# A change to a kernel

A Trainium2 kernel in raw Bass. Each change is traced through the code before it is run; then its result is given, and at the end why.

## The inputs

From the reference program:

~~~python
D_MODEL = 1024
BATCH = 1
SEQ = 512
DEPTH = 1
DEC_BATCH = 1
DEC_SEQ = 64
PAST_LEN = 1024
CHUNK = 64
N_Q_HEADS = 8
N_KV_HEADS = 2
GQA = N_Q_HEADS // N_KV_HEADS
HEAD_DIM = 64
WINDOW = 128
WINDOW_BLOCKS = WINDOW // CHUNK
BAND = (WINDOW_BLOCKS + 1) * CHUNK
ATT_CACHE = min(WINDOW, PAST_LEN)
ROPE_DIM = HEAD_DIM // 4
ROPE_THETA = 500000.0
ATT_WIDTH = N_Q_HEADS * HEAD_DIM
KV_WIDTH = N_KV_HEADS * HEAD_DIM
SSM_GROUP = 16
SSM_WIDTH = D_MODEL // 2
N_SSM_GROUPS = SSM_WIDTH // SSM_GROUP
SSM_STATE = 64
MIX_WIDTH = ATT_WIDTH + SSM_WIDTH
IN_WIDTH = ATT_WIDTH + 2 * KV_WIDTH + SSM_WIDTH
N_MEM = 256
CA_HEADS = 4
CA_HEAD_DIM = 128
CA_WIDTH = CA_HEADS * CA_HEAD_DIM
N_EXPERT_GROUPS = 4
EXPERTS_PER_GROUP = 8
N_EXPERTS = N_EXPERT_GROUPS * EXPERTS_PER_GROUP
TOP_K = 2
D_EXPERT = 512
MOE_BLOCK = 256
EPS = 1e-6
NEG = -1e30
F32 = jnp.float32
kernel_name = 'hymba_style_streaming_swa_s5_hmoe_step'
~~~

The reference program's inputs, by name, type and shape:

~~~text
x_prompt: float32 [1, 512, 1024]
x_sample: float32 [1, 64, 1024]
cache_attn_k: float32 [1, 1, 128, 2, 64]
cache_attn_v: float32 [1, 1, 128, 2, 64]
state_ssm_re: float32 [1, 1, 32, 64]
state_ssm_im: float32 [1, 1, 32, 64]
cache_mem_k: float32 [1, 1, 256, 4, 128]
cache_mem_v: float32 [1, 1, 256, 4, 128]
mem_prompt: float32 [1, 256, 1024]
norm_mix: float32 [1, 1024]
w_in: float32 [1, 1024, 1280]
q_norm: float32 [1, 64]
k_norm: float32 [1, 64]
attn_sink: float32 [1, 8]
ssm_lambda_re: float32 [1, 32, 64]
ssm_lambda_im: float32 [1, 32, 64]
ssm_log_dt: float32 [1, 32]
ssm_b_re: float32 [1, 32, 64, 16]
ssm_b_im: float32 [1, 32, 64, 16]
ssm_c_re: float32 [1, 32, 16, 64]
ssm_c_im: float32 [1, 32, 16, 64]
ssm_d: float32 [1, 32, 16]
ssm_w_glu: float32 [1, 32, 16, 16]
ssm_b_glu: float32 [1, 32, 16]
norm_attn_out: float32 [1, 512]
norm_ssm_out: float32 [1, 512]
w_out: float32 [1, 1024, 1024]
norm_cross: float32 [1, 1024]
norm_mem: float32 [1, 1024]
w_cq: float32 [1, 1024, 512]
w_ck: float32 [1, 1024, 512]
w_cv: float32 [1, 1024, 512]
cq_norm: float32 [1, 128]
ck_norm: float32 [1, 128]
w_co: float32 [1, 512, 1024]
norm_ffn: float32 [1, 1024]
w_router_group: float32 [1, 1024, 4]
b_router_group: float32 [1, 4]
w_router_expert: float32 [1, 1024, 32]
b_router_expert: float32 [1, 32]
w_e_gate: float32 [1, 32, 1024, 512]
w_e_up: float32 [1, 32, 1024, 512]
w_e_down: float32 [1, 32, 512, 1024]
~~~

## The kernel

This version passes the check below. Parts that the changes do not touch are left out, as marked.

~~~python
import math
import numpy as np
DM, SEQ, DEC, PAST = 1024, 512, 64, 1024
NTOK = SEQ + DEC
P = 128
T = 5
HD, NQ, NKV = 64, 8, 2
ROPE = 16
NG, SG, SN = 32, 16, 64
NPAIR = NG // 2
L = 8
NCH_P, NCH_S = SEQ // L, DEC // L
NCH = NCH_P + NCH_S
# ... lines 14 to 20 left out
ROWS = [P, P, P, P, DEC]
TOK0 = [0, 128, 256, 384, 512]
# ... lines 23 to 31 stand in the diff
       'ssm_d', 'ssm_w_glu', 'ssm_b_glu', 'norm_attn_out', 'norm_ssm_out', 'w_out', 'norm_cross',
       'norm_mem', 'w_cq', 'w_ck', 'w_cv', 'cq_norm', 'ck_norm', 'w_co', 'norm_ffn', 'w_router_group',
       'b_router_group', 'w_router_expert', 'b_router_expert', 'w_e_gate', 'w_e_up', 'w_e_down']
OUTS = [('y_prompt', (1, SEQ, DM)), ('y_sample', (1, DEC, DM)),
# ... lines 36 to 38 left out
        ('attn_k_sample', (1, 1, DEC, 2, 64)), ('attn_v_sample', (1, 1, DEC, 2, 64)),
        ('ssm_re_sample', (1, 1, NG, SN)), ('ssm_im_sample', (1, 1, NG, SN))]
def constants():
    ident = np.eye(P, dtype=np.float32)
    tri = np.triu(np.ones((P, P), np.float32), 1)
    inv = 500000.0 ** (-np.arange(0, ROPE, 2, dtype=np.float32) / ROPE)
    rope = np.zeros((P, T, 2, 16), np.float32)
    for t in range(T):
        pos = (TOK0[t] + np.arange(P)) if t < 4 else (PAST + np.arange(P))
        ang = (pos.astype(np.float32)[:, None] * inv[None, :].astype(np.float32)).astype(np.float32)
        c, s = np.cos(ang), np.sin(ang)
        rope[:, t, 0] = np.concatenate([c, c], 1)
        rope[:, t, 1] = np.concatenate([-s, s], 1)
    mask = np.zeros((P, P + 2 * P), np.float32)
    for b in (0, 64):
        mask[b, 0:64] = 1.0
        mask[b + 1, 64:128] = 1.0
        mask[b, P + 192:P + 256] = -1e30
        mask[b + 1, P:P + 64] = -1e30
    row = np.concatenate([np.arange(4, 0, -1), np.arange(8, 0, -1), 64 * np.arange(1, 9),
                          64 * np.arange(NEXP), 64 * (31 - np.arange(NEXP)), np.arange(N_OVF)])
    row = np.broadcast_to(row.astype(np.float32)[None], (P, row.size))
    return {'c_ident': ident, 'c_tri': tri, 'c_rope': rope.reshape(P, -1), 'c_mask': mask,
            'c_row': np.ascontiguousarray(row)}
CONSTS = constants()
def build(nc, A):
# ... lines 65 to 70 left out
    with ExitStack() as ctx:
# ... lines 72 to 89 left out
        xT = view(wide, 0, 8, NTOK)
# ... lines 91 to 93 left out
        w_in = view(slot[0], 0, 8, 1280)
        usb = view(slot[0], 10240, 512)
# ... lines 96 to 99 left out
        uc = view(slot[0], 0, 8, 512)
        yc = uc
        ucg = view(slot[0], 6400, NG, P)
# ... lines 103 to 113 left out
        w_cq = view(slot[0], 4096, 8, 512)
        w_co = view(slot[0], 8192, 4, DM)
        WB = view(slot[1], 0, 2, NPAIR, P)
        GLU = view(slot[1], 0, NG, P)
        Wt = view(slot[1], 4096, 2, NPAIR, P)
        M = view(slot[1], 8192, NG, P)
# ... lines 120 to 148 left out
        x1T = view(wide, 0, 8, P)
        qc = view(wide, 1024, 512)
# ... lines 151 to 153 left out
        oT = view(wide, 4096, 4, P)
# ... lines 155 to 174 left out
        gqk = sb("gqk", [P, 2, 64])
        gcol = sb("gcol", [P, 42])
        sinkr = sb("sinkr", [P, 2, 8])
        tiny = sb("tiny", [P, 192])
        ssm_s = sb("ssm_s", [P, 24, NPAIR])
# ... lines 180 to 186 left out
        mixT = xT
        g_mix, g_cross, g_mem = gcol[:, 0:8], gcol[:, 8:16], gcol[:, 16:24]
        g_ao, g_so, g_cq = gcol[:, 24:28], gcol[:, 28:32], gcol[:, 32:33]
        g_ffn = gcol[:, 34:42]
        bank = [ctx.enter_context(nc.psum_tensor(f"bank{b}", [P, 512], F32)) for b in range(8)]
# ... lines 192 to 202 left out
        S = {n: sem(n) for n in names}
        block = ctx.enter_context(nc.Block())
        @block.sync
        def _(sp):
# ... lines 207 to 220 left out
            for t in range(T):
                r = ROWS[t]
                sp.wait_ge(S['u_sent'], t + 1)
# ... lines 224 to 229 left out
            sp.wait_ge(S['proj_ps'], T)
            ld(uc[0:NCH, :, :], u_dram.rearrange("(c s) n -> c s n", s=L), 'uc_ld')
            sp.wait_ge(S['qk_ready'], 5)
# ... lines 233 to 239 stand in the diff
                       Kt[32 * r:32 * r + 16, :, :, 0:P - s * SG].rearrange("p g a n -> p (g a) n"), 'm_ready')
            sp.wait_ge(S['b_ps'], 6)
            ld(w_out_a[:, :, :], A['w_out'][0, 0:512, :].rearrange("(p k) n -> p k n", k=4), 'ld_wout')
            sp.wait_ge(S['cleared'], 1)
            for h in range(4):
                cols = slice(256 * h, 256 * h + 256)
                ld(slots_in[0:24 * P, cols].rearrange("(b p) n -> p b n", p=P),
                   zero[:, :].unsqueeze(1).to_broadcast([P, 24, 256]), 'zero_done')
# ... lines 248 to 332 left out
        def _(pool):
# ... lines 334 to 356 left out
            e = lambda z: z.unsqueeze(3).to_broadcast(shp)
            f = lambda z: z.unsqueeze(2).to_broadcast(shp)
            V4 = [V[:, i].rearrange("p a (n m) -> p a n m", m=SG) for i in range(2)]
            t4 = pooltmp.rearrange("p (a n m) -> p a n m", a=NPAIR, n=9)
            tt(t4, e(powj[:, 1]), f(CT[:, 1]), ALU.mult)
            tt(V4[0], e(powj[:, 0]), f(CT[:, 0]), ALU.mult)
            tt(V4[0], V4[0], t4, ALU.add)
            tt(t4, e(powj[:, 1]), f(CT[:, 0]), ALU.mult)
# ... lines 365 to 370 stand in the diff
            link(pool.tensor_copy(ES, SN_))
            def square():
# ... lines 373 to 395 left out
            for i in range(2):
# ... lines 397 to 405 stand in the diff
                   A['ssm_w_glu'][0].rearrange("g p q -> p g q"), 'ld_glu')
# ... lines 407 to 423 left out
            for c in range(2):
                pool.indirect_dma_start(
                    out=slots_in, out_offset=bass.IndirectOffsetOnAxis(ap=idx[0:DEC, 5 * c + 4:5 * c + 5], axis=0),
                    in_=h3[4][0:DEC, :], in_offset=None).then_inc(S['sc_done0'], 16)
            pool.wait_ge(S['sc_done0'], 64)
            pool.wait_ge(S['sc_done1'], 96)
            def load_x(b, j, waited):
                if waited is not None:
                    pool.wait_ge(S['xgt_ps'], waited)
                    pool.nop()
                pool.dma_start(xg[j][0:CAP, :], slots_in[bass.ds(b * CAP, CAP), :]).then_inc(S[f'xg_ld{j}'], 16)
# ... lines 435 to 440 left out
            load_x(0, 0, None)
# ... lines 442 to 451 stand in the diff
            pool.wait_ge(S['y_out1'], 32 * 16)
# ... lines 453 to 469 left out
        def _(pe):
            def tr(out, in_, n, s=None):
                i = pe.transpose(out, in_, ident[0:n, 0:n])
                if s:
                    i.then_inc(S[s], 1)
                return i
# ... lines 476 to 483 left out
            def c_transposes(a):
# ... lines 485 to 487 left out
                else:
                    pe.wait_ge(S['c_sb'], 1)
# ... lines 490 to 492 left out
            def x_transposes(t):
                r = ROWS[t]
                pe.wait_ge(S[f'ld_x{t}'], 16)
                xv = x[:, t, :].rearrange("p (q k) -> p k q", k=8)
                for h in range(2):
                    if t:
                        pe.wait_ge(S['xt_sb'], 2 * (t - 1) + h + 1)
                    for k in range(4):
                        m = tr(bank[h][:, r * k:r * k + r], xv[0:r, 4 * h + k, :], r)
                    m.then_inc(S['xt_ps'], 1)
            def project(t):
                r = ROWS[t]
# ... lines 505 to 518 stand in the diff
                    pe.wait_ge(S['qk_ready'], n + 1)
                    if n:
                        pe.wait_ge(S['qkt_sb'], n)
                    for i in range(4):
                        tr(bank[5][:, P * i:P * i + r], qk[0:r, P * i:P * i + P], r)
                else:
                    r = P
# ... lines 526 to 549 stand in the diff
                    for pr in range(NPAIR):
                        a, r = divmod(pr, 4)
                        out = bank[7][32 * r:32 * r + 16, P * a:P * a + P]
                        pe.matmul(out, Bb[rows, 0, pr, :], V[rows, 0, pr, 0:P], start=True, stop=False)
                        m = pe.matmul(out, Bb[rows, 1, pr, :], V[rows, 1, pr, 0:P], start=False, stop=True)
                    m.then_inc(S['k_ps'], 1)
            def ssm_bank(u):
# ... lines 557 to 563 stand in the diff
                        pe.wait_ge(S['u_sb'], u - 1)
                    for o in range(lo, hi):
                        g = 2 * (o % 16) + o // 16
                        m = tr(ssm_bank(u)[:, (o - lo) * NCH:(o - lo + 1) * NCH],
                               ucg[0:NCH, g, :], NCH)
                    m.then_inc(S['u_ps'], 1)
            def b_matmuls():
                pe.wait_ge(S['u_sb'], 6)
                for u, (lo, hi) in enumerate(UNITS):
                    if u >= 2:
                        pe.wait_ge(S['b_sb'], u - 1)
                    for o in range(lo, hi):
                        a, pr = divmod(o, NPAIR)
# ... lines 577 to 582 left out
            def y_matmuls():
# ... lines 584 to 586 left out
                for u, (lo, hi) in enumerate(UNITS):
                    if u >= 2:
                        pe.wait_ge(S['y_sb'], u - 1)
                    for o in range(lo, hi):
                        g2, pr = divmod(o, NPAIR)
# ... lines 592 to 626 left out
            def my_transposes():
                for u in range(8):
# ... lines 629 to 634 left out
                    for i in range(4):
                        m = tr(ssm_bank(u)[:, NCH * i:NCH * i + NCH], yc[0:NCH, 4 * th + i, P * k:P * k + P], NCH)
                    m.then_inc(S['my_ps'], 1)
# ... lines 638 to 645 stand in the diff
                    par, kv = divmod(b, 2)
                    rows = slice(64 * par, 64 * par + 64)
                    if i:
                        pe.wait_ge(S['pt_sb'], 4 * (i - 1) + b + 1)
                    if i < 4:
                        for s in range(2):
                            pe.matmul(bank[b][:, 256 * s:256 * s + w], maskb[rows, 0:P],
                                      maskb[rows, P + 256 - w:P + 256], start=s == 0, stop=False, skip_group_check=True)
                    for s in range(2):
                        m = pe.matmul(bank[b][0:r, 256 * s:256 * s + w], qT[rows, 2 * kv + s, TOK0[i]:TOK0[i] + r],
                                      kT[rows, kv, k0:k0 + w], start=i == 4 and s == 0, stop=s == 1,
                                      skip_group_check=True)
                m.then_inc(S['s_ps'], 1)
# ... lines 659 to 682 left out
            def att_transposes(i):
# ... lines 684 to 686 left out
                for k in range(4):
                    m = tr(bank[5][:, r * k:r * k + r], av[0:r, k, :], r)
                m.then_inc(S['at_ps'], 1)
            def out_attention(t):
                r = ROWS[t]
                if t == 0:
                    pe.wait_ge(S['ld_wout'], 16)
# ... lines 694 to 700 stand in the diff
                r = ROWS[t]
# ... lines 702 to 705 left out
                if t >= 2:
# ... lines 707 to 713 stand in the diff
                if a == 0:
# ... lines 715 to 717 left out
                for h in range(2):
                    for k in range(4):
                        m = tr(bank[2 * a + h][:, P * k:P * k + P], mxv[:, 4 * h + k, :], P)
# ... lines 721 to 743 left out
            def cross_q(t):
# ... lines 745 to 750 left out
                for h in range(2):
                    for k in range(4):
                        m = tr(bank[h][:, r * k:r * k + r], xv[0:r, 4 * h + k, :], r)
                    m.then_inc(S['xt_ps'], 1)
                pe.wait_ge(S['ld_wcq'], 16)
# ... lines 756 to 762 stand in the diff
                pe.wait_ge(S['cqn'], t + 1)
# ... lines 764 to 766 left out
                for h in range(CAH):
                    m = tr(bank[3][:, P * h:P * h + r], qc[0:r, P * h:P * h + P], r)
# ... lines 769 to 775 left out
            def cross_out(t):
# ... lines 777 to 794 left out
                pe.wait_ge(S['co_sb'], t + 1)
# ... lines 796 to 802 stand in the diff
                r = ROWS[t]
# ... lines 804 to 807 left out
                for h in range(2):
                    for k in range(4):
                        m = tr(bank[2 + h][:, r * k:r * k + r], xv[0:r, 4 * h + k, :], r)
# ... lines 811 to 817 left out
            def counts():
                pe.wait_ge(S['oh_ready'], 1)
# ... lines 820 to 848 stand in the diff
            att_transposes(0)
            out_attention(0)
            att_out(1)
            scores(2)
# ... lines 853 to 966 left out
        def _(act):
            def cp(out, in_, s, **kw):
                return act.activation(out, in_, ACT.Identity if kw else ACT.Copy, **kw).then_inc(S[s], 1)
# ... lines 970 to 979 left out
            for a, n in ((0, 'ssm_c_re'), (1, 'ssm_c_im')):
                for d in range(2):
# ... lines 982 to 999 stand in the diff
                act.wait_ge(S['rms'], 1)
# ... lines 1001 to 1007 stand in the diff
                if t == 4:
                    act.wait_ge(S['kout'], 32)
                act.activation(qk[0:r, 0:512], bank[2][0:r, :], ACT.Identity, scale=rt_)
                act.activation(qk[0:r, 512:640], bank[3][0:r, 0:128], ACT.Identity, scale=rt_).then_inc(S['proj_sb'], 1)
            def qkt_evac(n):
                act.wait_ge(S['qk_ps'], n + 1)
                if n < 5:
                    r = ROWS[n]
                    act.activation(qT[:, :, TOK0[n]:TOK0[n] + r],
                                   bank[5][:, :].rearrange("p (a b) -> p a b", a=4)[:, :, 0:r], ACT.Copy)
                    kc = KCOL[n]
# ... lines 1019 to 1039 stand in the diff
                for r in range(4):
# ... lines 1041 to 1055 stand in the diff
                    act.activation(dst[:, lo * NCH:hi * NCH], bank[6 + u % 2][:, 0:(hi - lo) * NCH], ACT.Copy).then_inc(S[s], 1)
            def att_exp(i):
# ... lines 1058 to 1066 left out
            def pt_evac(i):
# ... lines 1068 to 1070 left out
                for b in range(4):
# ... lines 1072 to 1075 left out
                    if i == 4:
                        act.activation(PT[:, 4 * b:4 * b + 4:2, 0:r], ps[:, 0:4:2, 0:r], ACT.Copy)
                        act.activation(PT[0:64, 4 * b + 1:4 * b + 4:2, 0:r], ps[0:64, 1:4:2, 0:r], ACT.Copy
                                       ).then_inc(S['pt_sb'], 1)
                    elif i == 0:
                        act.activation(PT[:, 4 * b:4 * b + 4:2, 0:r], ps[:, 0:4:2, 0:r], ACT.Copy).then_inc(S['pt_sb'], 1)
                    else:
                        act.activation(PT[:, 4 * b:4 * b + 4, :], ps, ACT.Copy).then_inc(S['pt_sb'], 1)
            def att_squares(i):
# ... lines 1085 to 1093 stand in the diff
            att_exp(1)
            pt_evac(1)
# ... lines 1096 to 1103 left out
            act.activation(finrow[0:16, :], bank[6][0:16, :], ACT.Copy).then_inc(S['fin_sb'], 1)
            act.wait_ge(S['z_sb'], 6)
            act.activation(Z, Z, ACT.Tanh, scale=0.5).then_inc(S['ssm_act'], 1)
# ... lines 1107 to 1128 left out
            for u in range(8):
# ... lines 1130 to 1132 left out
                act.activation(dst, bank[6 + u % 2][:, 0:4 * NCH].rearrange("p (t c) -> p c t", t=4), ACT.Identity,
                               scale=g_so[:, k:k + 1]).then_inc(S['my_sb'], 1)
            act.wait_ge(S['rms'], 2)
            for a in range(2):
                act.wait_ge(S['mk_ps'], a + 1)
                act.activation(mkt[a], bank[4 + a][:, :], ACT.Identity, scale=tiny[:, 68 + a:69 + a]).then_inc(S['mk_sb'], 1)
# ... lines 1139 to 1144 left out
            def mkT_evac(n):
# ... lines 1146 to 1148 left out
                act.activation(mkT[:, :, P * n:P * n + P], bank[4 + n % 2][:, :].rearrange("p (a b) -> p a b", a=4),
                               ACT.Copy).then_inc(S['mkT_sb'], 1)
# ... lines 1151 to 1156 left out
            for a in range(2):
                act.wait_ge(S['mv_ps'], a + 1)
                act.activation(mv[:, a, :], bank[6 + a][:, :], ACT.Identity, scale=tiny[:, 68 + a:69 + a]).then_inc(S['mv_sb'], 1)
            mkT_evac(2)
            mkT_evac(3)
            def cross_q(t):
                r = ROWS[t]
# ... lines 1164 to 1170 stand in the diff
                act.activation(qcT[:, :, 0:r], bank[3][:, :].rearrange("p (a b) -> p a b", a=4)[:, :, 0:r], ACT.Identity,
                               scale=gcol[:, 33:34]).then_inc(S['cqT_sb'], 1)
# ... lines 1173 to 1211 left out
            act.wait_ge(S['rms'], 4)
            for t in range(4):
                act.activation(h3[t], x[:, t, :], ACT.Identity, scale=tiny[:, 85 + t:86 + t]).then_inc(S['h3a'], 1)
            act.wait_ge(S['asked'], 2)
            act.activation(rt[:, RT_EG:RT_EG + 20], rt[:, RT_EG:RT_EG + 20], ACT.Exp).then_inc(S['answered'], 1)
            act.wait_ge(S['asked'], 3)
            act.activation(rt[:, RT_D:RT_D + 5], rt[:, RT_D:RT_D + 5], ACT.Exp).then_inc(S['answered'], 1)
            def expert(jj, b):
                act.wait_ge(S['xgt_ps'], b + 1)
                act.activation(xgT[jj].rearrange("p a b -> p (a b)"), bank[jj][:, :], ACT.Copy).then_inc(S['xgt_sb'], 1)
# ... lines 1222 to 1224 left out
                act.activation(act1, bank[2 + jj][:, 0:256], ACT.Tanh, scale=0.5).then_inc(S['silu'], 1)
# ... lines 1226 to 1228 left out
                act.activation(hT.rearrange("p a b -> p (a b)"), bank[4][:, 0:256], ACT.Copy).then_inc(S['ht_sb'], 1)
            act.wait_ge(S['slots_ready'], 1)
            act.wait_ge(S['sc_done0'], 32)
            act.activation(h3[4][0:DEC, :], x[0:DEC, 4, :], ACT.Identity, scale=tiny[0:DEC, 89:90]).then_inc(S['h3a'], 1)
# ... lines 1233 to 1241 left out
            with act.Fori(0, N_OVF - 1) as k:
                with act.If(novf > k + 1):
                    act.wait_ge(S['xgt_ps'], k + 34)
                    act.activation(xgT[0].rearrange("p a b -> p (a b)"), bank[0][:, :], ACT.Copy).then_inc(S['xgt_sb'], 1)
                    act.wait_ge(S['gu_used'], k + 34)
                    act.wait_ge(S['hact_ready'], k + 33)
                    act.activation(act1, bank[2][:, 0:256], ACT.Tanh, scale=0.5).then_inc(S['silu'], 1)
                    act.wait_ge(S['ht_ps'], k + 34)
                    act.wait_ge(S['dn_used'], k + 33)
                    act.activation(hT.rearrange("p a b -> p (a b)"), bank[4][:, 0:256], ACT.Copy).then_inc(S['ht_sb'], 1)
# ... lines 1252 to 1263 left out
        def _(v):
# ... lines 1265 to 1275 left out
            def rsqrt(out, in_, scale, rows, n, s=None):
                a, y, t_ = rs_v[0:rows, 0:n], rs_y[0:rows, 0:n], rs_t[0:rows, 0:n]
                ts(a, in_, scale, EPS, ALU.mult, ALU.add)
                ts(y.bitcast(I32), a.bitcast(I32), -0.5, 1597463007.0, ALU.mult, ALU.add)
                for i in range(3):
                    stt(t_, y, -0.5, y, ALU.mult, ALU.mult)
                    tt(t_, t_, a, ALU.mult)
                    if i < 2 or s is None:
# ... lines 1284 to 1293 stand in the diff
            link(v.tensor_copy(smrow[0:32, 768:896].rearrange("p (a b) -> p a b", a=8),
# ... lines 1295 to 1300 stand in the diff
            v.tensor_copy(g_so, bank[7][:, 192:196]).then_inc(S['sm'], 1)
            def constants():
                v.wait_ge(S['ld_const'], 16 * 12)
                link(v.tensor_copy(trib[:, 0:P], trif))
                v.memset(trib[:, P:2 * P], 1.0)
                link(v.tensor_copy(maskb[:, :], maskf[:, :]))
                ts(gqk[:, 0, :], gqk[:, 0, :], HD ** -0.5, None, ALU.mult)
                ts(gcol[:, 33:34], gcol[:, 32:33], CAD ** -0.5, None, ALU.mult)
                link(v.tensor_copy(sinkr[:, 1, :].rearrange("p (a b) -> p a b", a=2),
                                   sinkr[:, 0, :].rearrange("p (b a) -> p a b", a=2)))
                v.nop().then_inc(S['cst'], 1)
# ... lines 1312 to 1315 left out
            def ssm_scalars():
# ... lines 1317 to 1335 left out
                v.tensor_scalar(COSA, W2, -1.0, math.pi / 2, ALU.mult, ALU.add).then_inc(S['asked'], 1)
# ... lines 1337 to 1350 left out
                v.wait_ge(S['answered'], 1)
# ... lines 1352 to 1384 left out
                v.wait_ge(S['c_sb'], 2)
# ... lines 1386 to 1399 left out
            def c_evac(a):
# ... lines 1401 to 1404 left out
                v.tensor_scalar(CT[64:128, a], ps[64:128, :, 1, :], f_, None, ALU.mult).then_inc(S['c_sb'], 1)
            def ssm_wb():
                shp = [P, NPAIR, L, SG]
                e = lambda z: z.unsqueeze(3).to_broadcast(shp)
                f = lambda z: z.unsqueeze(2).to_broadcast(shp)
                o4 = [WB[:, i].rearrange("p a (n m) -> p a n m", m=SG) for i in range(2)]
                t4 = wbtmp.rearrange("p (a n m) -> p a n m", a=NPAIR, n=L)
                tt(t4, e(powr[:, 1]), f(Bb[:, 1]), ALU.mult)
                tt(o4[0], e(powr[:, 0]), f(Bb[:, 0]), ALU.mult)
                tt(o4[0], o4[0], t4, ALU.subtract)
# ... lines 1415 to 1430 stand in the diff
                tt(sq[0:r, :], qk[0:r, :], qk[0:r, :], ALU.mult)
                link(v.tensor_reduce(tiny[0:r, 90:100], sq[0:r, :].rearrange("p (a b) -> p a b", a=10), AX.X, ALU.add))
                rsqrt(tiny[0:r, 100:110], tiny[0:r, 90:100], 1.0 / HD, r, 10)
                q3 = qk[0:r, :].rearrange("p (a b) -> p a b", a=10)
                s3 = sq[0:r, :].rearrange("p (a b) -> p a b", a=10)
                tt(s3, q3, tiny[0:r, 100:110].unsqueeze(2).to_broadcast([r, 10, HD]), ALU.mult)
                v.tensor_tensor(q3[:, 0:8], s3[:, 0:8], gqk[0:r, 0:1, :].to_broadcast([r, 8, HD]), ALU.mult)
                tt(q3[:, 8:10], s3[:, 8:10], gqk[0:r, 1:2, :].to_broadcast([r, 2, HD]), ALU.mult)
                cc = rope[0:r, t, 0:1, :].to_broadcast([r, 10, 16])
                s_lo = rope[0:r, t, 1:2, 0:8].to_broadcast([r, 10, 8])
                s_hi = rope[0:r, t, 1:2, 8:16].to_broadcast([r, 10, 8])
# ... lines 1442 to 1444 left out
                tt(s3[:, :, 0:16], q3[:, :, 0:16], cc, ALU.mult)
# ... lines 1446 to 1465 stand in the diff
            qk_norm(4)
            v.wait_ge(S['uc_ld'], 16)
            v.tensor_copy(ucg[0:NCH].rearrange("p (g b) (s q) -> p b g s q", b=2, q=SG)[:, 0],
                          uc[0:NCH].rearrange("p s (g b q) -> p b g s q", b=2, q=SG)[:, 0]).then_inc(S['ucg'], 1)
            Br, Bi = Bst[:, 0], Bst[:, 1]
            fl = lambda z: z.rearrange("p a b -> p (a b)")
            Tc, Ts, Brf, Bif = fl(Trot[:, 0]), fl(Trot[:, 1]), fl(Br), fl(Bi)
# ... lines 1473 to 1479 stand in the diff
                    tt(W2, mi, b_, ALU.mult)
# ... lines 1481 to 1513 left out
            def z_add():
                bv = Db[:, 1, :].rearrange("p (a g) -> p g a", g=2)
                for u, (lo, hi) in enumerate(UNITS):
# ... lines 1517 to 1519 left out
                    v.tensor_tensor(Z[:, lo * NCH:hi * NCH].rearrange("p (a c) -> p a c", a=n),
                                    bank[6 + u % 2][:, 0:n * NCH].rearrange("p (a c) -> p a c", a=n),
                                    bv[:, g2, a0:a0 + n].unsqueeze(2).to_broadcast([P, n, NCH]), ALU.add).then_inc(S['z_sb'], 1)
# ... lines 1523 to 1565 left out
            def att_T(i):
                r = ROWS[i]
                v.wait_ge(S['at_ps'], i + 1)
                v.tensor_tensor(mixT[:, 0:4, TOK0[i]:TOK0[i] + r],
                                bank[5][:, 0:4 * r].rearrange("p (a b) -> p a b", a=4),
                                g_ao.unsqueeze(2).to_broadcast([P, 4, r]), ALU.mult).then_inc(S['at_sb'], 1)
            def x1_add(n):
                half, t = divmod(n, T)
                b = 4 if half == 0 else 2 * (t % 2)
                r = ROWS[t]
# ... lines 1576 to 1582 stand in the diff
            att_denominator(0)
# ... lines 1584 to 1628 left out
            def mk_norm(a):
# ... lines 1630 to 1638 left out
                v.tensor_tensor(mk3, ms3, gck[:, :].unsqueeze(1).to_broadcast([P, CAH, CAD]), ALU.mult).then_inc(S['mkn'], 1)
# ... lines 1640 to 1646 left out
            def cross_x(t):
                r = ROWS[t]
                for h in range(2):
                    v.wait_ge(S['xt_ps'], 2 * (T + t) + h + 1)
                    v.tensor_tensor(x1T[:, 4 * h:4 * h + 4, 0:r], bank[h][:, 0:4 * r].rearrange("p (a b) -> p a b", a=4),
                                    g_cross[:, 4 * h:4 * h + 4].unsqueeze(2).to_broadcast([P, 4, r]), ALU.mult
                                    ).then_inc(S['xt_sb'], 1)
            def cross_q(t):
                r = ROWS[t]
                v.wait_ge(S['cq_sb'], t + 1)
# ... lines 1657 to 1671 left out
            def cross_p(t):
# ... lines 1673 to 1675 left out
                v.tensor_tensor(cP[0:r], cP[0:r], tiny[0:r, 176:180].unsqueeze(2).to_broadcast([r, CAH, 256]), ALU.mult
                                ).then_inc(S['cpn'], 1)
            def x2_add(t):
                r = ROWS[t]
# ... lines 1680 to 1686 stand in the diff
            for t in range(T):
# ... lines 1688 to 1694 left out
            def route():
# ... lines 1696 to 1723 left out
                v.tensor_tensor(eg, lg, bc(gm.unsqueeze(2), T, 4), ALU.subtract).then_inc(S['asked'], 1)
                v.wait_ge(S['answered'], 2)
# ... lines 1726 to 1736 left out
                v.tensor_tensor(d, m2, m1, ALU.subtract).then_inc(S['asked'], 1)
                v.wait_ge(S['answered'], 3)
# ... lines 1739 to 1792 left out
            v.wait_ge(S['rms'], 4)
# ... lines 1794 to 1851 left out
~~~

## The check

Each version is built for the chip and then run in the instruction-level simulator with its race detector on. The run must end, and the outputs must be finite and agree with the reference within bounds. A version can fail by a data race, a semaphore race, a deadlock, NaN or inf, wrong values, a read of memory that it has not written, or a refusal by the build. The simulator fills memory that was never written with NaN and refuses most reads of bytes that still belong to an earlier tile. The race detector takes semaphore waits and drains, with what follows from them, as order. Queue order serves between TensorE's matmuls and transposes, except in the row-tile case below; on another engine it does not order a compute instruction's write after an earlier compute instruction's read, whatever the distance. It also counts as data races, when nothing orders them, two engines on one PSUM bank and 32-partition quadrant, reads included; two matmuls from different row tiles of one tiling mode into one bank and quadrant; and two Pool instructions in which different Q7 cores both read or both write the same 16 partitions, the cores being counted from each operand's start partition. A wait on an engine's compute instruction covers its earlier compute instructions. Most reads of SBUF or PSUM bytes last written under another tensor's name are refused, padding included.

## Change 1, to the kernel above

~~~diff
--- before.py
+++ after.py
@@ -23,9 +23,12 @@
 KCOL = [0, 128, 256, 384, 640]
 VIDX = [0, 1, 2, 3, 5]
 PHYS = [1, 2, 0]
+UROWS = [slice(0, P)] * 4 + [slice(DEC, P)]
 UNITS = [(0, 7), (7, 14), (14, 16), (16, 23), (23, 30), (30, 32)]
 MAGIC = 12582912.0
 RT_EG, RT_D, RT_G1, RT_G2 = 185, 470, 480, 485
+def half_rows(t, h):
+    return slice(0, P) if t < 4 else slice(DEC * h, DEC * h + DEC)
 INS = ['x_prompt', 'x_sample', 'cache_attn_k', 'cache_attn_v', 'state_ssm_re', 'state_ssm_im',
        'cache_mem_k', 'cache_mem_v', 'mem_prompt', 'norm_mix', 'w_in', 'q_norm', 'k_norm', 'attn_sink',
        'ssm_lambda_re', 'ssm_lambda_im', 'ssm_log_dt', 'ssm_b_re', 'ssm_b_im', 'ssm_c_re', 'ssm_c_im',
@@ -233,7 +236,7 @@
             ld(A['attn_k_sample'][0, 0].rearrange("s h d -> s (h d)"), qk[0:DEC, 512:640], 'kout')
             ld(A['attn_v_sample'][0, 0].rearrange("s h d -> s (h d)"), vt[0:DEC, 5, :], 'kout')
             sp.wait_ge(S['k_sb'], 2)
-            sp.wait_ge(S['ssm_made'], 3)
+            sp.wait_ge(S['ssm_made'], 2)
             for s in range(L):
                 for r in range(4):
                     ld(M[s * SG:s * SG + SG, 8 * r:8 * r + 8, s * SG:P],
@@ -365,6 +368,9 @@
             tt(V4[1], e(powj[:, 0]), f(CT[:, 1]), ALU.mult)
             pool.tensor_tensor(V4[1], V4[1], t4, ALU.subtract).then_inc(S['ssm_made'], 1)
             pool.wait_ge(S['ssm_made'], 1)
+            pool.wait_ge(S['wb_ready'], 1)
+            pool.wait_ge(S['cst'], 1)
+            pool.memset(M.rearrange("p a b -> p (a b)"), 0.0).then_inc(S['ssm_made'], 1)
             q = lambda i: ssm_s[:, i, :]
             SN_, CS_, RHO8, EC, ES, E1, E2 = q(8), q(9), q(15), q(16), q(17), q(22), q(23)
             link(pool.tensor_copy(EC, CS_))
@@ -397,9 +403,7 @@
                 link(pool.tensor_copy(Trot[:, i, :, NCH_P:NCH], Trot[:, i, :, 0:NCH_S]))
             link(pool.tensor_copy(R8[:, :, :], RHO8.unsqueeze(2).to_broadcast([P, NPAIR, NCH])))
             pool.memset(R8[:, :, 0:NCH:NCH_P], 0.0).then_inc(S['ssm_made'], 1)
-            pool.wait_ge(S['wb_ready'], 1)
-            pool.memset(M.rearrange("p a b -> p (a b)"), 0.0).then_inc(S['ssm_made'], 1)
-            pool.wait_ge(S['wt_ps'], 8)
+            pool.wait_ge(S['wt_ps'], 16)
             link(pool.memset(GLU.rearrange("p a b -> p (a b)"), 0.0))
             for s in range(L):
                 ld(GLU[s * SG:s * SG + SG, :, s * SG:s * SG + SG],
@@ -442,10 +446,10 @@
             load_x(1, 1, None)
             with pool.Fori(0, 15) as it:
                 for j in range(2):
+                    load_x(it * 2 + (j + 2), j, it * 2 + (j + 1))
                     store_y(it * 2 + j, j, it * 2 + (j + 1))
-                    load_x(it * 2 + (j + 2), j, it * 2 + (j + 1))
+            load_x(32, 0, 31)
             store_y(30, 0, 31)
-            load_x(32, 0, 31)
             store_y(31, 1, 32)
             store_y(32, 0, 33)
             pool.wait_ge(S['y_out0'], 32 * 17)
@@ -505,14 +509,20 @@
                 pe.wait_ge(S['xt_sb'], 2 * t + 2)
                 if t:
                     pe.wait_ge(S['proj_sb'], t)
+                u_rows = UROWS[t]
                 for k in range(8):
                     if t == 0 and k % 4 == 0:
                         pe.wait_ge(S[f'ld_win{k // 4}'], 32)
                     lhs = xT[:, k, TOK0[t]:TOK0[t] + r]
+                    pe.matmul(bank[3][0:r, 0:256], lhs, w_in[:, k, 512:768], start=k == 0, stop=k == 7)
                     pe.matmul(bank[2][0:r, :], lhs, w_in[:, k, 0:512], start=k == 0, stop=k == 7)
-                    pe.matmul(bank[3][0:r, 0:256], lhs, w_in[:, k, 512:768], start=k == 0, stop=k == 7)
-                    m = pe.matmul(bank[4][0:r, :], lhs, w_in[:, k, 768:1280], start=k == 0, stop=k == 7)
-                m.then_inc(S['proj_ps'], 1)
+                    m = pe.matmul(bank[4][u_rows, :], lhs, w_in[:, k, 768:1280], start=k == 0, stop=k == 7)
+                    if t in (3, 4):
+                        if k == 7:
+                            m.then_inc(S['proj_ps'], 1)
+                        w_transposes(8 * (t - 3) + k)
+                if t < 3:
+                    m.then_inc(S['proj_ps'], 1)
             def qk_transposes(n):
                 if n < 5:
                     r = ROWS[n]
@@ -526,24 +536,25 @@
                     pe.wait_ge(S['ld_cache'], 32)
                     pe.wait_ge(S['qkt_sb'], n)
                 for i in range(2):
-                    m = tr(bank[6][:, P * i:P * i + r],
+                    m = tr(bank[6 if n < 5 else 5][:, P * i:P * i + r],
                            kdup[0:r, 2 * i:2 * i + 2, :].rearrange("p d n -> p (d n)"), r)
                 m.then_inc(S['qk_ps'], 1)
-            def w_transposes():
-                pe.wait_ge(S['wb_ready'], 1)
-                pe.wait_ge(S['c_sb'], 2)
-                for u in range(8):
-                    if u:
-                        pe.wait_ge(S['wt_sb'], u)
-                    for i in range(4):
-                        a, pr = divmod(4 * u + i, NPAIR)
-                        m = tr(bank[7][:, P * i:P * i + P], WB[:, a, pr, :], P)
-                    m.then_inc(S['wt_ps'], 1)
+            def w_transposes(u):
+                if u == 0:
+                    pe.wait_ge(S['wb_ready'], 1)
+                    pe.wait_ge(S['c_sb'], 2)
+                if u >= 2:
+                    pe.wait_ge(S['wt_sb'], u - 1)
+                for i in range(2):
+                    a, pr = divmod(2 * u + i, NPAIR)
+                    c0 = 256 * (u % 2) + P * i
+                    m = tr(bank[7][:, c0:c0 + P], WB[:, a, pr, :], P)
+                m.then_inc(S['wt_ps'], 1)
             def k_matmuls():
                 pe.wait_ge(S['ssm_made'], 1)
                 for g2 in range(2):
                     if g2 == 0:
-                        pe.wait_ge(S['wt_sb'], 8)
+                        pe.wait_ge(S['wt_sb'], 16)
                     else:
                         pe.wait_ge(S['k_sb'], 1)
                     rows = slice(64 * g2, 64 * g2 + 64)
@@ -557,7 +568,7 @@
                 return bank[6 + u % 2]
             def u_transposes():
                 pe.wait_ge(S['ucg'], 2)
-                pe.wait_ge(S['qkt_sb'], 6)
+                pe.wait_ge(S['qkt_sb'], 5)
                 pe.wait_ge(S['k_sb'], 2)
                 for u, (lo, hi) in enumerate(UNITS):
                     if u >= 2:
@@ -638,8 +649,10 @@
             def scores(i):
                 r = ROWS[i]
                 if i == 0:
+                    pe.wait_ge(S['qkt_sb'], 4)
+                    pe.wait_ge(S['cst'], 1)
+                if i == 4:
                     pe.wait_ge(S['qkt_sb'], 6)
-                    pe.wait_ge(S['cst'], 1)
                     pe.wait_ge(S['ld_const'], 16 * 12)
                 k0, w = (0, P) if i == 0 else (512, 192) if i == 4 else ((i - 1) * P, 2 * P)
                 for b in range(4):
@@ -694,7 +707,7 @@
                 pe.wait_ge(S['at_sb'], t + 1)
                 for k in range(4):
                     for h in range(2):
-                        m = pe.matmul(bank[4 + h][0:r, :], mixT[:, k, TOK0[t]:TOK0[t] + r],
+                        m = pe.matmul(bank[4 + h][half_rows(t, h), :], mixT[:, k, TOK0[t]:TOK0[t] + r],
                                       w_out_a[:, k, 512 * h:512 * h + 512], start=k == 0, stop=k == 3)
                 m.then_inc(S['wo_ps'], 1)
             def out_ssm(t):
@@ -707,7 +720,7 @@
                     pe.wait_ge(S['x1'], T + t - 1)
                 for k in range(4):
                     for h in range(2):
-                        m = pe.matmul(bank[2 * (t % 2) + h][0:r, :], mixT[:, 4 + k, TOK0[t]:TOK0[t] + r],
+                        m = pe.matmul(bank[2 * (t % 2) + h][half_rows(t, h), :], mixT[:, 4 + k, TOK0[t]:TOK0[t] + r],
                                       w_out_s[:, k, 512 * h:512 * h + 512], start=k == 0, stop=k == 3)
                 m.then_inc(S['wo_ps'], 1)
             def mem_transposes(a):
@@ -756,7 +769,12 @@
                 for k in range(8):
                     if k % 4 == 0:
                         pe.wait_ge(S['xt_sb'], 2 * (T + t) + k // 4 + 1)
-                    m = pe.matmul(bank[2][0:r, :], x1T[:, k, 0:r], w_cq[:, k, :], start=k == 0, stop=k == 7)
+                    if t < 4:
+                        m = pe.matmul(bank[2][0:r, :], x1T[:, k, 0:r], w_cq[:, k, :], start=k == 0, stop=k == 7)
+                    else:
+                        for h in range(2):
+                            m = pe.matmul(bank[2][half_rows(t, h), 0:256], x1T[:, k, 0:r], w_cq[:, k, 256 * h:256 * h + 256],
+                                          start=k == 0, stop=k == 7)
                 m.then_inc(S['cq_ps'], 1)
             def cross_scores(t):
                 r = ROWS[t]
@@ -796,7 +814,7 @@
                 pe.wait_ge(S['ld_wco'], 16)
                 for k in range(4):
                     for h in range(2):
-                        m = pe.matmul(bank[h][0:r, :], oT[:, k, 0:r], w_co[:, k, 512 * h:512 * h + 512],
+                        m = pe.matmul(bank[h][half_rows(t, h), :], oT[:, k, 0:r], w_co[:, k, 512 * h:512 * h + 512],
                                       start=k == 0, stop=k == 3)
                 m.then_inc(S['cw_ps'], 1)
             def router(t):
@@ -820,29 +838,28 @@
                 hot = hotb
                 pe.matmul(bank[5][:, 0:160], trib[:, 0:P], hot, start=True, stop=True)
                 pe.matmul(bank[6][:, 0:160], trib[:, P:2 * P], hot, start=True, stop=True).then_inc(S['cnt_ps'], 1)
+            x_transposes(0)
+            project(0)
             small()
-            x_transposes(0)
+            x_transposes(1)
             c_transposes(0)
             c_transposes(1)
-            x_transposes(1)
-            project(0)
+            project(1)
             x_transposes(2)
-            project(1)
             qk_transposes(0)
+            project(2)
             x_transposes(3)
-            project(2)
             qk_transposes(1)
-            w_transposes()
+            project(3)
             x_transposes(4)
-            project(3)
             qk_transposes(2)
             project(4)
             qk_transposes(3)
             k_matmuls()
+            scores(0)
             qk_transposes(4)
+            u_transposes()
             qk_transposes(5)
-            scores(0)
-            u_transposes()
             b_matmuls()
             att_out(0)
             scores(1)
@@ -982,18 +999,17 @@
                     ld(Craw[:, a, :, d, :], A[n][0].rearrange("(a g) q n -> (g q) a n", a=4), 'ld_c')
             for a, n in ((0, 'ssm_b_re'), (1, 'ssm_b_im')):
                 ld(Braw[:, a, :, :], A[n][0].rearrange("(a b) n p -> (b n) a p", b=2), 'ld_b')
-            act.wait_ge(S['asked'], 1)
-            act.activation(ssm_s[:, 8:10, :], ssm_s[:, 6:8, :], ACT.Sin).then_inc(S['answered'], 1)
             def squares(t):
                 r = ROWS[t]
                 act.wait_ge(S[f'ld_x{t}'], 16)
                 if t:
                     act.wait_ge(S['ssx'], t)
                 act.activation(x_sq[0:r, :], x[0:r, t, :], ACT.Square, accum_out=tiny[0:r, t:t + 1]).then_inc(S['ssx'], 1)
+            act.wait_ge(S['cleared'], 1)
             for t in range(T):
-                if t == 0:
-                    act.wait_ge(S['cleared'], 1)
                 squares(t)
+            act.wait_ge(S['asked'], 1)
+            act.activation(ssm_s[:, 8:10, :], ssm_s[:, 6:8, :], ACT.Sin).then_inc(S['answered'], 1)
             def proj_evac(t):
                 r = ROWS[t]
                 act.wait_ge(S['proj_ps'], t + 1)
@@ -1001,7 +1017,7 @@
                 if t:
                     act.wait_ge(S['u_stored'], 16 * t)
                 rt_ = tiny[0:r, 8 + t:9 + t]
-                act.activation(usb[0:r, :], bank[4][0:r, :], ACT.Identity, scale=rt_).then_inc(S['u_sent'], 1)
+                act.activation(usb[0:r, :], bank[4][UROWS[t], :], ACT.Identity, scale=rt_).then_inc(S['u_sent'], 1)
                 act.activation(vt[0:r, VIDX[t], :], bank[3][0:r, 128:256], ACT.Identity, scale=rt_)
                 if t:
                     act.wait_ge(S['qk_ps'], t)
@@ -1019,21 +1035,25 @@
                 else:
                     r, kc = P, 512
                 act.activation(kT[:, :, kc:kc + r],
-                               bank[6][:, 0:256].rearrange("p (a b) -> p a b", a=2)[:, :, 0:r], ACT.Copy).then_inc(S['qkt_sb'], 1)
-            def wt_evac():
-                for u in range(8):
+                               bank[6 if n < 5 else 5][:, 0:256].rearrange("p (a b) -> p a b", a=2)[:, :, 0:r], ACT.Copy).then_inc(S['qkt_sb'], 1)
+            def wt_evac(units):
+                for u in units:
                     act.wait_ge(S['wt_ps'], u + 1)
-                    act.activation(Wt[:, u // 4, 4 * (u % 4):4 * (u % 4) + 4, :].rearrange("p a b -> p (a b)"),
-                                   bank[7][:, :], ACT.Copy).then_inc(S['wt_sb'], 1)
+                    a, pr = divmod(2 * u, NPAIR)
+                    act.activation(Wt[:, a, pr:pr + 2, :].rearrange("p a b -> p (a b)"),
+                                   bank[7][:, 256 * (u % 2):256 * (u % 2) + 256], ACT.Copy).then_inc(S['wt_sb'], 1)
             proj_evac(0)
             proj_evac(1)
             qkt_evac(0)
             proj_evac(2)
             qkt_evac(1)
-            wt_evac()
+            wt_evac(range(7))
             proj_evac(3)
+            wt_evac(range(7, 9))
             qkt_evac(2)
+            wt_evac(range(9, 15))
             proj_evac(4)
+            wt_evac(range(15, 16))
             qkt_evac(3)
             for g2 in range(2):
                 act.wait_ge(S['k_ps'], g2 + 1)
@@ -1041,15 +1061,14 @@
                     m = act.activation(Kt[32 * r:32 * r + 16, g2, :, :].rearrange("p a n -> p (a n)"),
                                        bank[7][32 * r:32 * r + 16, :], ACT.Copy)
                 m.then_inc(S['k_sb'], 1)
+            act.wait_ge(S['uc_ld'], 16)
+            uview = uc[0:NCH].rearrange("p s (g b q) -> p b g s q", b=2, q=SG)
+            gview = ucg[0:NCH].rearrange("p (g b) (s q) -> p b g s q", b=2, q=SG)
+            act.activation(gview[:, 1], uview[:, 1], ACT.Copy).then_inc(S['ucg'], 1)
             qkt_evac(4)
             for d in range(2):
                 act.dma_start(kdup.rearrange("p (a d) n -> p a d n", d=2)[:, :, d, :], A['cache_attn_k'][0, 0]
                               ).then_inc(S['ld_cache'], 16)
-            act.wait_ge(S['uc_ld'], 16)
-            uview = uc[0:NCH].rearrange("p s (g b q) -> p b g s q", b=2, q=SG)
-            gview = ucg[0:NCH].rearrange("p (g b) (s q) -> p b g s q", b=2, q=SG)
-            act.activation(gview[:, 1], uview[:, 1], ACT.Copy).then_inc(S['ucg'], 1)
-            qkt_evac(5)
             def unit_evac(dst, ps, s):
                 for u, (lo, hi) in enumerate(UNITS):
                     act.wait_ge(S[ps], u + 1)
@@ -1085,9 +1104,10 @@
                 r = ROWS[i]
                 act.wait_ge(S['a_ready'], i + 1)
                 act.activation(a_sq[0:r, :], atile[0:r, :], ACT.Square, accum_out=tiny[0:r, 64:65]).then_inc(S['ssa'], 1)
-            act.wait_ge(S['ssm_made'], 2)
+            act.wait_ge(S['ssm_made'], 3)
             att_exp(0)
             unit_evac(U, 'u_ps', 'u_sb')
+            qkt_evac(5)
             unit_evac(Bst.rearrange("p a b c -> p (a b c)"), 'b_ps', 'b_sb')
             pt_evac(0)
             att_squares(0)
@@ -1164,7 +1184,13 @@
                 act.wait_ge(S['cq_ps'], t + 1)
                 if t == 0:
                     act.wait_ge(S['rms'], 3)
-                act.activation(qc[0:r, :], bank[2][0:r, :], ACT.Identity, scale=tiny[0:r, 185 + t:186 + t]).then_inc(S['cq_sb'], 1)
+                rt_ = tiny[0:r, 185 + t:186 + t]
+                if t < 4:
+                    act.activation(qc[0:r, :], bank[2][0:r, :], ACT.Identity, scale=rt_).then_inc(S['cq_sb'], 1)
+                else:
+                    act.activation(qc[0:r, 0:256], bank[2][half_rows(t, 0), 0:256], ACT.Identity, scale=rt_)
+                    act.activation(qc[0:r, 256:512], bank[2][half_rows(t, 1), 0:256], ACT.Identity, scale=rt_
+                                   ).then_inc(S['cq_sb'], 1)
             def cross_qT(t):
                 r = ROWS[t]
                 act.wait_ge(S['cqT_ps'], t + 1)
@@ -1284,10 +1310,21 @@
                         stt(out if i == 2 else y, t_, 1.5, y, ALU.add, ALU.mult)
                     else:
                         v.scalar_tensor_tensor(out, t_, 1.5, y, ALU.add, ALU.mult).then_inc(S[s], 1)
+            def xt_evac(t):
+                r = ROWS[t]
+                for h in range(2):
+                    v.wait_ge(S['xt_ps'], 2 * t + h + 1)
+                    if t == 0 and h == 0:
+                        v.wait_ge(S['ld_gain'], 16)
+                    v.tensor_tensor(xT[:, 4 * h:4 * h + 4, TOK0[t]:TOK0[t] + r],
+                                    bank[h][:, 0:4 * r].rearrange("p (a b) -> p a b", a=4),
+                                    g_mix[:, 4 * h:4 * h + 4].unsqueeze(2).to_broadcast([P, 4, r]), ALU.mult
+                                    ).then_inc(S['xt_sb'], 1)
             v.memset(tiny[:, :], 1.0).then_inc(S['dve_step'], 1)
             step[0] += 1
             v.wait_ge(S['dve_step'], step[0])
             v.memset(zero[:, :], 0.0).then_inc(S['cleared'], 1)
+            xt_evac(0)
             v.wait_ge(S['ld_ssm'], 16 * 8)
             v.tensor_copy(smrow[0:16, 256:384].rearrange("p (a b) -> p a b", a=2),
                           smrow[0:16, 1024:1026].unsqueeze(2).to_broadcast([16, 2, 64]))
@@ -1295,6 +1332,8 @@
                                smrow[0:32, 1026:1042].unsqueeze(1).to_broadcast([32, 8, 16])))
             v.tensor_copy(smrow[0:32, 896:1024].rearrange("p (a b) -> p a b", a=8),
                           smrow[0:32, 1042:1058].unsqueeze(1).to_broadcast([32, 8, 16])).then_inc(S['sm'], 1)
+            v.wait_ge(S['ssx'], T)
+            rsqrt(tiny[:, 8:13], tiny[:, 0:5], 1.0 / DM, P, 5, 'rms')
             v.wait_ge(S['sm_ps'], 1)
             link(v.tensor_copy(ssm_s[:, 0:5, :].rearrange("p a b -> p (a b)"), bank[7][:, 0:80]))
             link(v.tensor_copy(Db[:, :, :].rearrange("p a b -> p (a b)"), bank[7][:, 128:192]))
@@ -1415,16 +1454,6 @@
                 tt(t4, e(powr[:, 1]), f(Bb[:, 0]), ALU.mult)
                 tt(o4[1], e(powr[:, 0]), f(Bb[:, 1]), ALU.mult)
                 v.tensor_tensor(o4[1], o4[1], t4, ALU.add).then_inc(S['wb_ready'], 1)
-            def xt_evac(t):
-                r = ROWS[t]
-                for h in range(2):
-                    v.wait_ge(S['xt_ps'], 2 * t + h + 1)
-                    if t == 0 and h == 0:
-                        v.wait_ge(S['ld_gain'], 16)
-                    v.tensor_tensor(xT[:, 4 * h:4 * h + 4, TOK0[t]:TOK0[t] + r],
-                                    bank[h][:, 0:4 * r].rearrange("p (a b) -> p a b", a=4),
-                                    g_mix[:, 4 * h:4 * h + 4].unsqueeze(2).to_broadcast([P, 4, r]), ALU.mult
-                                    ).then_inc(S['xt_sb'], 1)
             def qk_norm(t):
                 r = ROWS[t]
                 v.wait_ge(S['proj_sb'], t + 1)
@@ -1446,20 +1475,17 @@
                 tt(q3[:, :, 0:16], s3[:, :, 0:16], tb, ALU.add)
                 v.tensor_copy(kdup[0:r, :, :].rearrange("p (a d) n -> p a d n", d=2),
                               q3[:, 8:10, :].unsqueeze(2).to_broadcast([r, 2, 2, HD])).then_inc(S['qk_ready'], 1)
-            xt_evac(0)
+            xt_evac(1)
             c_evac(0)
             c_evac(1)
             ssm_scalars()
-            xt_evac(1)
             ssm_b()
-            v.wait_ge(S['ssx'], T)
-            rsqrt(tiny[:, 8:13], tiny[:, 0:5], 1.0 / DM, P, 5, 'rms')
-            constants()
             xt_evac(2)
             ssm_wb()
             qk_norm(0)
             xt_evac(3)
             qk_norm(1)
+            constants()
             xt_evac(4)
             qk_norm(2)
             qk_norm(3)
@@ -1473,7 +1499,7 @@
             X1, X2 = rot[:, 0].rearrange("p (a b) -> p a b", a=NPAIR), rot[:, 1].rearrange("p (a b) -> p a b", a=NPAIR)
             def scan_in():
                 v.wait_ge(S['b_sb'], 6)
-                v.wait_ge(S['ssm_made'], 2)
+                v.wait_ge(S['ssm_made'], 3)
                 mr, mi = powj[:, 0, :, 8], powj[:, 1, :, 8]
                 for dst, a_, b_, op in ((Br, H0R, H0I, ALU.subtract), (Bi, H0I, H0R, ALU.add)):
                     tt(W1, mr, a_, ALU.mult)
@@ -1576,7 +1602,7 @@
                 v.wait_ge(S['wo_ps'], n + 1)
                 for h in range(2):
                     m = v.tensor_tensor(x[0:r, t, 512 * h:512 * h + 512], x[0:r, t, 512 * h:512 * h + 512],
-                                        bank[b + h][0:r, :], ALU.add)
+                                        bank[b + h][half_rows(t, h), :], ALU.add)
                 m.then_inc(S['x1'], 1)
             att_max(0)
             scan_in()
@@ -1680,7 +1706,7 @@
                 v.wait_ge(S['cw_ps'], t + 1)
                 for h in range(2):
                     m = v.tensor_tensor(x[0:r, t, 512 * h:512 * h + 512], x[0:r, t, 512 * h:512 * h + 512],
-                                        bank[h][0:r, :], ALU.add)
+                                        bank[h][half_rows(t, h), :], ALU.add)
                 m.then_inc(S['x2'], 1)
             cross_x(0)
             cross_q(0)
~~~

### Trace

1. Hunks in order.
- `UROWS`, `half_rows`: new row slices for the sample tile.
- SP: `ssm_made` wait before the `M` blocks, 3 to 2.
- Pool: the `M` memset moves up behind `wb_ready` and `cst`; the GLU wait becomes `wt_ps` 16; `load_x` goes before `store_y`.
- PE `project`: bank 3 goes before bank 2, bank 4 rows come from `UROWS`, and `w_transposes(8 * (t - 3) + k)` sits inside tiles 3 and 4.
- PE `qk_transposes`: unit 5 uses bank 5 instead of 6.
- PE `w_transposes(u)`: 16 units of two transposes, in alternating halves of bank 7.
- `k_matmuls` waits `wt_sb` 16; `u_transposes` waits `qkt_sb` 5; `scores` waits are regrouped.
- `out_attention`, `out_ssm`, `cross_q`, `cross_out` use row halves for t = 4.
- PE call order changes.
- ACT: Sin after the squares, `wt_evac` in pieces, `ucg` copy earlier, `qkt_evac(5)` later, `ssm_made` 3, `cq` split.
- DVE: `xt_evac` and rsqrt earlier, `constants()` later, matching row slices in the adds.

2. `M` and `ssm_made`. Pool increments: `V4[1]` is 1, the `M` memset is 2, the `R8` memset is 3. SP wants the cleared `M` and waits 2; ACT and `scan_in` wait 3, for Pool's work through the `R8` memset. Pool's counts follow its own order, with linked steps between, so the thresholds match the new meanings. `cst` comes after `constants()`, which now follows `ssm_wb`; the added Pool wait covers that move.

3. Pool loop. For it = 0, j = 0: `load_x(2, 0, 1)` waits `xgt_ps` 1, then `store_y(0, 0, 1)`. Last trip, it = 14, j = 1: `load_x(31, 1, 30)`, then `store_y(29, 1, 30)`. Afterwards `load_x(32, 0, 31)` follows the transposes of block 30. The buffer `xg[0]` is free once block 30 is transposed, so the load waits on the correct count. The body of `store_y` is left out.

4. Row halves. For t = 4, `bank[4][u_rows, :]` is partitions 64 to 127, and `lhs` has 64 columns, so shapes match. ACT reads `bank[4][UROWS[t], :]` into `usb[0:64]`: one PSUM input, one SBUF output. In `x1_add` the inputs are `x[0:64]` in SBUF and PSUM rows 64:128 for h = 1. The Trainium skill's VectorE page restricts two SBUF inputs starting in different quadrants, and there is only one here.

5. `cross_q` for t = 4 opens two groups in bank 2, at rows 0:64 and 64:128, both starting at k = 0. Does one start clear the other? The Trainium skill's PSUM page makes the cleared region the bank times the quadrants written, and these quadrants are disjoint. ACT reads each half into `qc[0:64, 0:256]` and `qc[0:64, 256:512]`, and the second copy carries `cq_sb`. Widths agree.

6. Does the new order deadlock early on? DVE does `xt_evac(0)`, the small rows, then rsqrt after `ssx` 5; ACT's squares need only `cleared` and loads. PE's `project(0)` needs `xt_sb` 2, then `small()`. ACT's Sin needs `asked` 1, which comes after `xt_evac(1)` and the two `c_evac`; PE issues `x_transposes(1)` and both `c_transposes` before `project(1)`. The cycle does not close. `proj_evac(1)` needs `qk_ps` 1, from `qk_transposes(0)`, which needs `qk_norm(0)`, which needs only `proj_sb` 1 and `x_transposes(2)` for `xt_evac(2)`. All are earlier on PE.

7. Tiles 3 and 4. `project(3)` reaches `w_transposes(0)` and waits `wb_ready` 1; `ssm_wb` precedes `qk_norm(0)` on DVE, so it arrives. ACT runs `wt_evac(range(7))` before `proj_evac(3)`. PE unit 6 waits `wt_sb` 5 and unit 7 waits 6; both are met by units 0 to 5. `proj_ps` 4 is attached to the k = 7 matmul, before unit 7. In `project(4)`, unit 8 waits 7, unit 9 waits 8 (evacuation of unit 7, after `proj_evac(3)`), and unit 15 waits 14. ACT evacuates 9 to 14 before `proj_evac(4)`. No hang there.

8. Now bank 7 under that handshake. PE has:
`if u >= 2:` / `pe.wait_ge(S['wt_sb'], u - 1)`
`c0 = 256 * (u % 2) + P * i`
`m = tr(bank[7][:, c0:c0 + P], WB[:, a, pr, :], P)`
ACT has `act.wait_ge(S['wt_ps'], u + 1)` and reads `bank[7][:, 256 * (u % 2):256 * (u % 2) + 256]`.
Each half is 256 fp32, 1 KiB, and bank 7 is one `[P, 512]` fp32 tensor, 2 KiB. Both halves are the same bank, on all four quadrants.

Unit 0: PE writes columns 0:256 and `wt_ps` becomes 1. ACT may then read 0:256. Unit 1: no `wt_sb` wait at all, and PE writes 256:512. The only waits between are none: `project(3)` at k = 1 has no `proj_sb` or other wait inside the loop. So ACT's read for unit 0 and PE's write for unit 1 are unordered.

Middle trip, u = 5: PE waits `wt_sb` 4, which covers the evacuation of unit 3. Evacuation of unit 4 needs `wt_ps` 5, already given, so it may read columns 0:256 while unit 5 writes 256:512. Unit 15 waits 14, leaving unit 14's evacuation free against it.

9. Could something else order them? The three matmuls between two units go to banks 3, 2 and 4 and bring PE no semaphore from ACT. Time spent on them is not an order. The byte ranges are disjoint, so the double buffering protects the data as bytes, but the Trainium skill's PSUM page says a different address in the same bank and quadrant still collides, and asks for guarding by bank. The check counts PE and ACT on one bank and quadrant as a race. The replaced code waited `wt_sb` u before unit u, which did close every such pair. This suspicion stands.

10. Remaining places. `scores(0)` now follows `k_matmuls` and waits `qkt_sb` 4, which follows `proj_evac(4)` on ACT, so the projection banks 2 and 3 are evacuated; `xt_sb` 10 was waited in `project(4)`, freeing 0 and 1. `qk_transposes(5)` in bank 5 waits `qkt_sb` 5, after ACT has read bank 5 for unit 4; `u_transposes` also waits 5, which frees bank 6. `kdup` is reloaded after `qkt_evac(4)`, which waited `qk_ps` 5. `qkt_evac(5)` follows the `U` evacuation, and PE issues `qk_transposes(5)` before `b_matmuls`, so this chain progresses.

11. Weighing. No deadlock was found in the reordered queues, and the row halves, thresholds and moved memset hold on the printed lines. The one fault is bank 7: from unit 1 on, a PE transpose writes one half while ACT may read the other, with no semaphore between. No wait on any schedule supplies this order, so the detector is expected to report it, first around `wt_evac` of unit 0 against `w_transposes(1)`. The forecast is a PSUM bank conflict.

Verdict before the run: it fails with a data race (chance of passing: 4 in 100).

### Result

The version failed with a data race.

~~~text
RaceCondition: Single-core race (core 0)
READ(gqk) without proper synchronization with prior op WRITE(gqk) that updates ld_const to 32, but this READ only waited on ld_const >= 0. The prior op is SDMA packets on SWDGE queue 0 (qPoolDynamic) engines 0,1,2,3,4,5,6,7,8,9,10,11,12,13,14,15 (#1 on engine 0).
Prior Instruction I-300 :  PL DMACopy out=[dt.float32@gqk_set:[[128, 128], [1, 64]]] in=[dt.float32@in_q_norm_set:[[0, 128], [1, 64]]] queue=qPoolDynamic mode=Copy oob_is_err=True cce_op=AluOpType.bypass single_packet=False ant_dge_precooked=False  update:S[ld_const]+=16
Current Instruction I-3973 : DVE TensorTensor wait:S[dve_step]>=140 out=[dt.float32@slot0_set+10752:[[12288, 128], [1, 512]]] in=[dt.float32@slot0_set+11392:[[12288, 128], [1, 512]], dt.float32@gqk_set:[[128, 128], [0, 8], [1, 64]]] op=AluOpType.mult 
~~~

## Trying a fix

The message names DVE instruction I-3973, a multiply that reads `gqk` broadcast to `[r, 8, HD]`: the `q3[:, 0:8]` line of `qk_norm`. Its `ld_const` wait is 0, while the Pool queue's load of `q_norm` into `gqk` raises `ld_const` to 32. On DVE the only printed wait is `16 * 12` in `constants()`, which also scales `gqk[:, 0, :]` by `HD ** -0.5`. The change moved that call behind `qk_norm(1)`, so tiles 0 and 1 read unguarded, unscaled gains.

`constants()` must precede `qk_norm(0)`; its former place, before `xt_evac(2)`, also keeps its old order against `ssm_wb`. Separately, step 8's bank 7 conflict stands: `w_transposes(u)` waits only for evacuation `u - 2`. Waiting `wt_sb` u closes that pair too.

~~~diff
--- before.py
+++ after.py
@@ -544,6 +544,6 @@
                     pe.wait_ge(S['wb_ready'], 1)
                     pe.wait_ge(S['c_sb'], 2)
-                if u >= 2:
-                    pe.wait_ge(S['wt_sb'], u - 1)
+                if u:
+                    pe.wait_ge(S['wt_sb'], u)
                 for i in range(2):
                     a, pr = divmod(2 * u + i, NPAIR)
@@ -1481,4 +1481,5 @@
             ssm_scalars()
             ssm_b()
+            constants()
             xt_evac(2)
             ssm_wb()
@@ -1486,5 +1487,4 @@
             xt_evac(3)
             qk_norm(1)
-            constants()
             xt_evac(4)
             qk_norm(2)
~~~

All loads counted by `ld_const` and the scaling now precede every `qk_norm`. The tighter handshake does not deadlock: unit 7 needs evacuations 0 to 6, all before `proj_evac(3)`; units 8 and 9 need 7 and 8, before `qkt_evac(2)`; unit 15 needs up to 14, before `proj_evac(4)`. Evacuation 15 precedes `qkt_evac(3)`. The remaining risk is a conflict in left-out lines around the earlier `M` memset or the reordered banks; a pass is likelier than not. Chance of passing: 76 in 100.

The patched version passed the check.

The run confirms that the patched version passes the simulator check (it was not run on a chip). The moved `constants()` cures the fault: load wait and scaling precede every `qk_norm`. It gives up the later place that the change gave the call. The bank 7 hunk also gives up the overlap between the two halves; no run tested it alone, so its need is unproven by runs. The Pool's `cst` wait now adds nothing to `wb_ready`.

## Why change 1 failed

The rule is the Trainium skill's DMA page: data has landed only once the full semaphore increment has arrived, so a reader must be ordered after it, as by a wait. Before the change, `constants()` stood ahead of every `qk_norm` on DVE and supplied that wait.

A chip would be harmed (not run): the gain could be read before it lands, and even once landed, q of tiles 0 and 1 would miss the factor 64 ** -0.5 = 0.125.

The trace in hindsight. The verdict of a data race was right, but the reported race is on `gqk`, not bank 7. Step 2 met the moved call and closed it falsely: "the added Pool wait covers that move". That wait orders only Pool, not DVE's own reads. Step 6 says `qk_norm(0)` "needs only `proj_sb` 1 and `x_transposes(2)` for `xt_evac(2)`"; it also needs `gqk` loaded and scaled. Step 11's "The one fault is bank 7" is false: the `gqk` fault was there as well.

Steps 8 and 9 stand on the printed lines and the PSUM page, though the failing run did not report that conflict. The patched version closes it by waiting `pe.wait_ge(S['wt_sb'], u)` for every unit after the first. Step 3 left `store_y` unseen.

To carry over. When a block that waits for loads and rewrites constants in place is moved later on its queue, list every reader of those constants that it now follows, on the same engine too.
